# A change to a kernel

A Trainium2 kernel in raw Bass. Each change is traced through the code before it is run; then its result is given, and at the end why.

## The inputs

From the reference program:

~~~python
D_MODEL = 1024
BATCH = 1
SEQ = 512
DEPTH = 1
CTX_LEN = 256
GRID_W = 64
EPS = 1e-6
DN_HEADS = 8
DN_DK = 128
DN_DV = 128
DN_QK = DN_HEADS * DN_DK
DN_V = DN_HEADS * DN_DV
DN_CONV = 3
DN_CHUNK = 64
ATTN_HEADS = 8
ATTN_KV_HEADS = 2
ATTN_GROUP = ATTN_HEADS // ATTN_KV_HEADS
ATTN_DH = 128
ATTN_Q = ATTN_HEADS * ATTN_DH
ATTN_KV = ATTN_KV_HEADS * ATTN_DH
Q_BLOCK = 128
ROPE_THETA = 10000.0
ROPE_FREQS = ATTN_DH // 4
FFN_HIDDEN = 2816
FFN_RES_WEIGHT = 0.5
N_MOD = 9
IN_SIZES = (2 * DN_QK + DN_V, DN_V, 4 * DN_HEADS, ATTN_Q, 2 * ATTN_KV, 2 * D_MODEL)
IN_W = 2 * DN_QK + DN_V + DN_V + 4 * DN_HEADS + ATTN_Q + 2 * ATTN_KV + 2 * D_MODEL
kernel_name = 'hybrid_deltanet_gqa_macaron_prefix_block'
_drawn_inputs = setup_inputs
def setup_inputs(seed: int = 0) -> dict:
    key = jax.random.key(seed)
    ks = jax.random.split(key, 28)
    f32 = jnp.float32
    def nrm(i, shape, std):
        return std * jax.random.normal(ks[i], shape, f32)
    def gain(i, shape):
        return 1.0 + 0.1 * jax.random.normal(ks[i], shape, f32)
    dt = jnp.exp(jax.random.uniform(ks[15], (DEPTH, 2, DN_HEADS), f32, math.log(1e-3), math.log(1e-1)))
    return {
        'x': nrm(0, (BATCH, SEQ, D_MODEL), 1.0),
        'c': nrm(1, (BATCH, D_MODEL), 1.0),
        'ctx': nrm(2, (BATCH, CTX_LEN, D_MODEL), 1.0),
        'c_ctx': nrm(3, (D_MODEL,), 1.0),
        'w_mod': nrm(4, (DEPTH, D_MODEL, N_MOD * D_MODEL), 0.5 * D_MODEL ** -0.5),
        'b_mod': nrm(5, (DEPTH, N_MOD * D_MODEL), 0.01),
        'ffn1_pre': gain(6, (DEPTH, D_MODEL)),
        'ffn1_post': gain(7, (DEPTH, D_MODEL)),
        'ffn1_w_gu': nrm(8, (DEPTH, D_MODEL, 2 * FFN_HIDDEN), D_MODEL ** -0.5),
        'ffn1_w_down': nrm(9, (DEPTH, FFN_HIDDEN, D_MODEL), FFN_HIDDEN ** -0.5),
        'mix_pre': gain(10, (DEPTH, D_MODEL)),
        'mix_post': gain(11, (DEPTH, D_MODEL)),
        'w_in': nrm(12, (DEPTH, D_MODEL, IN_W), D_MODEL ** -0.5),
        'dn_conv': nrm(13, (DEPTH, DN_CONV, 2 * DN_QK + DN_V), DN_CONV ** -0.5),
        'dn_a_log': jnp.log(jax.random.uniform(ks[14], (DEPTH, 2, DN_HEADS), f32, 1.0, 16.0)),
        'dn_dt_bias': dt + jnp.log(-jnp.expm1(-dt)),
        'dn_out_norm': gain(16, (DEPTH, DN_DV)),
        'w_dn_out': nrm(17, (DEPTH, DN_V, D_MODEL), DN_V ** -0.5),
        'attn_q_norm': gain(18, (DEPTH, ATTN_DH)),
        'attn_k_norm': gain(19, (DEPTH, ATTN_DH)),
        'w_attn_out': nrm(20, (DEPTH, ATTN_Q, D_MODEL), ATTN_Q ** -0.5),
        'w_out': nrm(21, (DEPTH, D_MODEL, D_MODEL), D_MODEL ** -0.5),
        'ffn2_pre': gain(22, (DEPTH, D_MODEL)),
        'ffn2_post': gain(23, (DEPTH, D_MODEL)),
        'ffn2_w_gu': nrm(24, (DEPTH, D_MODEL, 2 * FFN_HIDDEN), D_MODEL ** -0.5),
        'ffn2_w_down': nrm(25, (DEPTH, FFN_HIDDEN, D_MODEL), FFN_HIDDEN ** -0.5),
    }
def setup_inputs(seed=0):
    import zlib
    import numpy as np
    out = dict(_drawn_inputs(seed))
    spreads = {}
    factors = {'b_mod': 3.823,
     'ffn1_post': 3.426,
     'attn_q_norm': 8.0,
     'attn_k_norm': 8.0,
     'ffn2_pre': 2.87,
     'ffn2_post': 3.91,
     'dn_out_norm': 3.493}
    for name, (base, spread) in spreads.items():
        noise = np.random.default_rng([zlib.crc32(name.encode()), seed]).standard_normal(out[name].shape)
        drawn = base * np.exp(spread * noise) if base else spread * noise
        out[name] = jnp.asarray(drawn.astype(out[name].dtype))
    for name, factor in factors.items():
        out[name] = (out[name] * factor).astype(out[name].dtype)
    return out
~~~

## The kernel

This version passes the check below. Parts that the changes do not touch are left out, as marked.

~~~python
import numpy as np
import concourse.bass as bass
from concourse import mybir
from concourse.alu_op_type import AluOpType as ALU
from contextlib import ExitStack
ACT = mybir.ActivationFunctionType
AX = mybir.AxisListType
F32 = mybir.dt.float32
F32R = mybir.dt.float32r
P = 128
D = 1024
KT = D // P
CTX, SEQ = 256, 512
T = CTX + SEQ
NC_CTX, NC_X = CTX // P, SEQ // P
NCH = NC_CTX + NC_X
EPS = 1e-6
H = 8
HKV = 2
DH = 128
HID = 2816 // P
# ... lines 22 to 26 left out
B_Q = B_KV + 5
B_DN = B_Q + H
# ... lines 29 to 35 left out
V_BMOD = 48
# ... lines 37 to 39 left out
G_CONV, G_BETA, G_GC, G_BEG, G_KD, G_DCY = 0, 9, 21, 33, 45, 57
NG = 69
class Blk:
    def __init__(self, base, it, j):
        at = base + j
        self.n = at + it * 4
        self.raw = at % RING
        self.pair = at % 2
        self.turn = at // 2 + it * 2
        self.load = at // RING + it
        self.base, self.it, self.j = base, it, j
    def ahead(self, d):
        return Blk(self.base, self.it, self.j + d)
def build(nc, W, WMOD, XT, VEC, CONV, CA, CB, OUT, XS, stop=None, dbg=None):
    ctx = ExitStack()
    with ctx:
# ... lines 56 to 63 left out
        h_hi = at("h_hi", 32, [KT, T], F32R)
        h_lo = at("h_lo", 56, [KT, T], F32R)
# ... lines 66 to 71 left out
        gall = at("gall", 85, [H, NG])
        cb = at("cb", 87.5, [14 * P + 2 * SEQ])
        w_mod = at("w_mod", 87.5, [2, KT, P])
        ident, ones, tri_ge, tri_le, swap = (ca[:, i, :] for i in range(5))
# ... lines 76 to 113 left out
        d_t = at("d_t", 138, [2, NCH, P])
        d_r = at("d_r", 144, [2, NCH, P])
# ... lines 116 to 118 left out
        d_rs = at("d_rs", 168, [SEQ + T])
        d_at = at("d_at", 174, [2, NC_X, P])
        d_qd = at("d_qd", 178, [2, NC_X, P])
# ... lines 122 to 124 left out
        d_c = at("d_c", 188, [3, T + 2])
        d_up = at("d_up", 197.125, [T + 4])
        d_z = at("d_z", 200.25, [SEQ])
# ... lines 128 to 130 left out
        hc = at("hc", 206.25, [NG])
# ... lines 132 to 141 left out
        ps = ctx.enter_context(nc.psum_tensor("ps", [P, 8, 512], F32))
        S = {}
        def s(name):
            if name not in S:
                S[name] = sem(name)
            return S[name]
        w_loaded = [s(f"w_loaded{i}") for i in range(RING)]
        wmod_loaded = [s(f"wmod_loaded{i}") for i in range(2)]
        psum_read = [s(f"psum_read{i}") for i in range(2)]
        segs_all = [(0, CTX, 0), (CTX, T, 1)]
        segs_x = [(CTX, T, 1)]
        def bank(blk, seg):
            b = 2 * blk.pair + seg
            return ps[:, b, 0:(CTX, SEQ)[seg]]
# ... lines 156 to 160 left out
        def loop(eng, iters, body, peel=False):
            if iters - peel > 0:
                with eng.Fori(0, iters - peel, 1) as it:
                    body(it)
            if peel:
                body(iters - 1)
        def all_read(eng, blocks):
            for p_ in range(2):
                eng.wait_ge(psum_read[p_], (blocks + 1 - p_) // 2 + 1)
# ... lines 170 to 184 left out
        def _(sp):
# ... lines 186 to 188 left out
            sp.dma_start(gall[:, :, 0:9], CONV).then_inc(s("conv_loaded"), 16)
# ... lines 190 to 211 left out
        def _(g):
            g.sem_inc(psum_read[0], 1)
            g.sem_inc(psum_read[1], 1)
            g.sem_inc(s("g_ready"), 1)
            g.sem_inc(s("o_at"), 1)
            g.sem_inc(s("head_done"), 1)
# ... lines 218 to 244 left out
            g.wait_ge(s("o_at"), H + 1)
            g.memset(d_up[:], 0.0).then_inc(s("d_up0"), 1)
            def bc(x):
                return x.unsqueeze(2).to_broadcast([P, x.shape[1], P])
            def head(h):
                g.wait_ge(s("d_e1"), h * 2 + 2)
                g.tensor_tensor(d_t[:, 1], d_t[:, 1], bc(hc[:, G_BETA + 6:G_BETA + 12]), ALU.mult).then_inc(s("d_eb1"), 1)
                def level(lv):
                    g.tensor_tensor(d_s[lv % 2][:, 1], d_l[:, 1], masks[:, 1, lv, :].unsqueeze(1).to_broadcast([P, NCH, P]),
                                    ALU.mult).then_inc(s("lvl1"), 1)
# ... lines 255 to 257 left out
                for d in range(2):
                    g.wait_ge(s("d_am"), h * 2 + (d + 1))
                    tri = (tri_le, tri_ge)[d]
                    g.tensor_tensor(d_at[:, d], d_at[:, d], tri.unsqueeze(1).to_broadcast([P, NC_X, P]),
                                    ALU.mult).then_inc(s("d_at"), 1)
                for lv in range(2, LEVELS):
# ... lines 264 to 267 left out
                    if lv == 2:
                        for d in range(2):
                            g.wait_ge(s("d_qe"), h * 2 + (d + 1))
                            g.tensor_tensor(d_qd[:, d], d_qd[:, d],
                                            d_c[:, 0, CTX + 2:T + 2].rearrange("p (c n) -> p c n", c=NC_X),
                                            ALU.mult).then_inc(s("d_qd"), 1)
                        g.wait_ge(s("d_tokc"), h * 2 + 2)
                    if lv in (3, 4):
                        d = lv - 3
                        g.tensor_tensor(d_kd[:, d], d_ktok[:], bc(hc[:, G_KD + 6 * d:G_KD + 6 * d + 6]),
                                        ALU.mult).then_inc(s("d_kd"), 1)
                for d in range(2):
                    g.wait_ge(s(f"lvl{d}"), h * 7 + 7)
                    g.tensor_tensor(d_l[:, d], d_vtok[:], bc(hc[:, G_BETA + 6 * d:G_BETA + 6 * d + 6]),
                                    ALU.mult).then_inc(s("d_kbvb"), 1)
                g.wait_ge(s("sv_q"), h * 28 + 24)
                g.tensor_tensor(d_s[1][:, 1], d_ktok[:], bc(hc[:, G_BEG + 6:G_BEG + 12]), ALU.mult).then_inc(s("d_kbvb"), 1)
# ... lines 285 to 288 left out
            g.wait_ge(s("gemm_done"), B_OUT + KT)
# ... lines 290 to 292 left out
        def _(a):
            zero, one, eps, eps_q = (small[:, i:i + 1] for i in range(4))
            def split(b):
                a.wait_ge(w_loaded[b.raw], (b.load + 1) * 16)
                a.activation(w_hi[:, b.pair], raw[:, b.raw], ACT.Copy).then_inc(s("w_hi"), 1)
            def step(b):
                a.wait_ge(s("gemm_done"), b.n + 1)
                if not (isinstance(b.n, int) and b.n + 2 >= NBLK):
                    split(b.ahead(2))
            def read_out(b, dst, seg_list, func=ACT.Copy):
                for lo, hi, sg_ in seg_list:
                    last = a.activation(dst(lo, hi), bank(b, sg_), func)
                last.then_inc(psum_read[b.pair], 1)
            def sumsq(r, src, lo):
# ... lines 307 to 312 left out
                for l, h_, sg_ in segs:
                    last = a.activation(n_rs[:, l:h_], ps[:, 4 + sg_, 0:h_ - l], ACT.Ln, bias=eps, scale=1.0 / D)
                last.then_inc(s("ln_ready"), 1)
                a.wait_ge(s("ln_ready"), r + 1)
                a.activation(n_rs[:, lo:T], n_rs[:, lo:T], ACT.Exp, scale=-0.5).then_inc(s("rstd"), 1)
            def pre_norm(r, p, lo):
                sumsq(r, lambda k: X[:, k, lo:T], lo)
                mi = (0, 3, 6)[p]
                for k in range(KT):
                    a.wait_ge(s("nrm_ready"), KT * p + k + 1)
                    for l, h_, sg_ in (segs_all if lo == 0 else segs_x):
                        last = a.activation(h_hi[:, k, l:h_], n_t[:, k % 2, l:h_], ACT.Identity,
                                            bias=mod[:, 8 * mi + k, sg_:sg_ + 1], scale=drv[:, 2 * p, k, sg_:sg_ + 1])
                    last.then_inc(s("h_rounded"), 1)
            def ffn(i, b0, seg_list, peel_last):
                lo = seg_list[0][0]
                for kind, b, n, c, hid in ffn_parts(b0):
                    last_part = peel_last and kind == "down" and c == 2
                    def up(it):
                        for j in range(4):
                            blk = Blk(b, it, j)
                            step(blk)
                            if j % 2 == 0:
                                read_out(blk, lambda l, h_: sg[:, l:h_], seg_list, ACT.Silu)
                            else:
                                a.wait_ge(psum_read[blk.pair], blk.turn + 2)
                                p_ = it * 2 + j // 2
                                a.activation(g_hi[:, bass.ds(p_, 1), lo:T].rearrange("p a n -> p (a n)"), gt[:, lo:T],
                                             ACT.Copy).then_inc(s("g_rounded"), 1)
                    def down(it):
                        for j in range(4):
                            blk = Blk(b, it, j)
                            step(blk)
                            if c == 0:
                                read_out(blk, lambda l, h_: Y[:, bass.ds(it * 4 + j, 1), l:h_].rearrange("p a n -> p (a n)"),
                                         seg_list)
                    loop(a, n // 4, up if kind == "up" else down, last_part)
            a.wait_ge(s("small_set"), 1)
            a.wait_ge(s("tables_loaded"), 16)
            a.activation(silc[:], vec[:, V_C:V_C + 2 * KT].rearrange("p (k c) -> p k c", c=2), ACT.Silu).then_inc(s("silc"), 1)
            split(Blk(0, 0, 0))
            split(Blk(0, 0, 1))
            a.wait_ge(s("x_loaded"), 16)
            pre_norm(0, 0, 0)
            ffn(0, B_FFN1, segs_all, False)
# ... lines 358 to 363 left out
            def item_norm(n, width):
                a.activation(a_sq[:, 0:width], a_raw[:, 0:width], ACT.Square).then_inc(s("at_sq"), 1)
                a.wait_ge(s("at_ss"), n + 1)
                if width == T:
                    a.activation(a_rs[:, 0:CTX], ps[:, 4, 0:CTX], ACT.Ln, bias=eps, scale=1.0 / DH)
                    a.activation(a_rs[:, CTX:T], ps[:, 5, 0:SEQ], ACT.Ln, bias=eps, scale=1.0 / DH).then_inc(s("at_ln"), 1)
                else:
                    a.activation(a_rs[:, 0:SEQ], ps[:, 4, 0:SEQ], ACT.Ln, bias=eps, scale=1.0 / DH).then_inc(s("at_ln"), 1)
                a.wait_ge(s("at_ln"), n + 1)
                a.activation(a_rs[:, 0:width], a_rs[:, 0:width], ACT.Exp, scale=-0.5).then_inc(s("at_rs"), 1)
            for j in range(2):
# ... lines 375 to 379 left out
                a.wait_ge(psum_read[blk.pair], blk.turn + 2)
                item_norm(j, T)
            for j in range(2, 4):
# ... lines 383 to 389 left out
                a.activation(a_v[:, :, j - 2, :].rearrange("p (b c) n -> p b c n", b=2),
                             ps[:, 6:8, 0:384].rearrange("p b (c n) -> p b c n", c=3), ACT.Copy).then_inc(s("at_vc"), 1)
# ... lines 392 to 394 left out
            a.wait_ge(psum_read[blk.pair], blk.turn + 2)
            a.activation(bt[0:16, 0, :], ba[0:16, :], ACT.Exp, scale=-1.0).then_inc(s("ba_e"), 1)
            a.activation(small[32:48, 8:9], vec[32:48, V_ALOG:V_ALOG + 1], ACT.Exp).then_inc(s("ba_e"), 1)
            a.wait_ge(s("ba_abs"), 2)
            a.activation(bt[32:48, 0, :], bt[32:48, 0, :], ACT.Exp, scale=-1.0).then_inc(s("ba_e"), 1)
# ... lines 400 to 402 left out
            a.activation(bgt[:, 1, :], bgt[:, 0, :], ACT.Exp).then_inc(s("ba_x"), 1)
# ... lines 404 to 408 left out
            a.activation(bgt[:, 2, :], bgt[:, 2, :], ACT.Exp).then_inc(s("ba_x"), 1)
            a.wait_ge(s("x_spilled"), 16)
            def q_rstd(n, sl):
                a.wait_ge(s("at_ss"), n + 3)
                a.activation(q_rs[sl], ps[:, 4 + sl, 0:SEQ], ACT.Ln, bias=eps, scale=1.0 / DH).then_inc(s("at_ln"), 1)
                a.wait_ge(s("at_ln"), n + 3)
                a.activation(q_rs[sl], q_rs[sl], ACT.Exp, scale=-0.5).then_inc(s("at_rs"), 1)
            def queries(it):
                for j in range(4):
# ... lines 418 to 421 left out
                    a.activation(q_raw[j % 2], bank(blk, 1), ACT.Copy).then_inc(psum_read[blk.pair], 1)
                    a.wait_ge(psum_read[blk.pair], blk.turn + 2)
# ... lines 424 to 428 left out
            a.wait_ge(s("gall"), 1)
            a.wait_ge(s("at_rot"), H + 2)
            def heads(it):
                a.wait_ge(s("o_at"), it * 4 + 1)
                a.activation(a_vc[:], a_v[:, :, bass.ds(it, 1), :].rearrange("p c a n -> p (c a) n"),
                             ACT.Copy).then_inc(s("at_vcur"), 1)
# ... lines 435 to 445 left out
                for i in range(16):
                    t = i % 4
                    a.wait_ge(s("at_max"), it * 16 + (i + 1))
                    a.activation(a_p[:, i % 2, :].rearrange("p (b n) -> p b n", b=2),
                                 ps[:, 4 + 2 * (i % 2):6 + 2 * (i % 2), 0:384],
                                 ACT.Exp, bias=a_m[:, 1, t:t + 1], scale=DH ** -0.5,
                                 accum_out=a_m[:, 2, t:t + 1]).then_inc(s("at_p"), 1)
                    if i:
                        evac_pt(i - 1)
                    if i >= 4 and t == 2:
                        out_head(i // 4 - 1)
                evac_pt(15)
                out_head(3)
# ... lines 459 to 503 stand in the diff
                        a.wait_ge(s("sv_q"), h * 28 + 4 * lv + gr + 1)
                        a.activation(d_q[:, d, 3 * hf:3 * hf + 3].rearrange("p c n -> p (c n)"), ps[:, 4 + gr, 0:384],
                                     ACT.Copy).then_inc(s("sv_qc"), 1)
                for gr in range(4):
                    d, hf = gr // 2, gr % 2
                    a.wait_ge(s("uw"), h * 4 + gr + 1)
                    a.activation(d_q[:, d, 3 * hf:3 * hf + 3].rearrange("p c n -> p (c n)"), ps[:, 4 + gr, 0:384],
                                 ACT.Copy).then_inc(s("u_c"), 1)
                a.wait_ge(s("sc_o"), h * 8 + 8)
                a.activation(d_o[:], ps[:, 0, :], ACT.Copy).then_inc(s("od_copy"), 1)
                a.wait_ge(s("od_sum"), h + 1)
                a.activation(d_sq[:, 0:SEQ], d_o[:], ACT.Square).then_inc(s("od_sq"), 1)
                a.wait_ge(s("od_ss"), h + 1)
                a.activation(d_rs[:, 0:SEQ], ps[:, 2, :], ACT.Ln, bias=eps, scale=1.0 / DH).then_inc(s("d_ln"), 1)
# ... lines 518 to 524 stand in the diff
            for src, dst in ((o_dn, odn_hi), (o_at, oat_hi)):
                a.activation(dst[:], src[:], ACT.Copy).then_inc(s("o_rounded"), 1)
            def merge(it):
                for j in range(4):
                    blk = Blk(B_MERGE, it, j)
                    step(blk)
                    dst = (m_a[:], m_s[:, 0, :], m_b[:], m_s[:, 1, :])[j]
# ... lines 532 to 535 left out
                    read_out(blk, lambda l, h_: dst, segs_x, ACT.Sigmoid if j % 2 else ACT.Copy)
                a.wait_ge(s("merged"), it + 2)
                a.activation(m_hi[:, bass.ds(it, 1), :].rearrange("p a n -> p (a n)"), m_b[:], ACT.Copy).then_inc(s("m_rounded"), 1)
# ... lines 539 to 544 left out
            a.wait_ge(s("gemm_done"), B_OUT)
# ... lines 546 to 554 left out
        def _(v):
            def split(b):
                v.wait_ge(s("w_hi"), b.n + 1)
                v.tensor_tensor(w_lo[:, b.pair], raw[:, b.raw], w_hi[:, b.pair].bitcast(F32), ALU.subtract)\
                 .then_inc(s("w_split"), 1)
            def step(b):
                if not (isinstance(b.n, int) and b.n + 2 >= NBLK):
                    split(b.ahead(2))
            def mod_out(u, slot):
                v.wait_ge(s("mod_mm"), u + 1)
                if isinstance(u, int):
                    dst, bias = mod[:, u, :], vec[:, V_BMOD + u:V_BMOD + u + 1]
                else:
                    dst = mod[:, bass.ds(u, 1), :].rearrange("p a c -> p (a c)")
                    bias = vec[:, bass.ds(u + V_BMOD, 1)]
                v.tensor_scalar(dst, ps[:, 6 + slot, 0:2], bias, None, ALU.add).then_inc(s("mod_out"), 1)
# ... lines 571 to 585 left out
            def pre_norm(r, p, lo):
# ... lines 587 to 596 left out
                for k in range(KT):
                    v.tensor_tensor(n_t[:, k % 2, lo:T], X[:, k, lo:T], n_rs[:, lo:T], ALU.mult).then_inc(s("nrm_ready"), 1)
# ... lines 599 to 610 left out
            def post_norm(r, p, lo):
                rstd(r, lo)
                v.wait_ge(s("h_ready"), KT * (p + 1))
                for k in range(KT):
                    if k >= 2:
                        v.wait_ge(s("x_new"), KT * p + k - 1)
                    v.tensor_tensor(n_t[:, k % 2, lo:T], Y[:, k, lo:T], n_rs[:, lo:T], ALU.mult).then_inc(s("yn"), 1)
                    v.wait_ge(s("yn"), KT * p + k + 1)
                    for l, h_, sg_ in (segs_all if lo == 0 else segs_x):
                        last = v.scalar_tensor_tensor(X[:, k, l:h_], n_t[:, k % 2, l:h_], drv[:, 2 * p + 1, k, sg_:sg_ + 1],
                                                      X[:, k, l:h_], ALU.mult, ALU.add)
                    last.then_inc(s("x_new"), 1)
                v.wait_ge(s("x_new"), KT * (p + 1))
            def ffn(i, b0, seg_list, peel_last, mod_from=None):
                lo = seg_list[0][0]
                u0 = mod_from
                pairs = i * HID
                ys = 2 * KT * i
                for kind, b, n, c, hid in ffn_parts(b0):
                    last_part = peel_last and kind == "down" and c == 2
                    def up(it, b=b, hid=hid, u0=u0):
                        for j in range(4):
                            blk = Blk(b, it, j)
                            step(blk)
                            if j % 2:
                                v.wait_ge(s("gemm_done"), blk.n + 1)
                                v.wait_ge(psum_read[1 - blk.pair], blk.ahead(-1).turn + 2)
                                v.wait_ge(s("g_ready"), it * 2 + (pairs + hid + j // 2 + 1))
                                for l, h_, sg_ in seg_list:
                                    last = v.tensor_tensor(gt[:, l:h_], sg[:, l:h_], bank(blk, sg_), ALU.mult)
                                last.then_inc(psum_read[blk.pair], 1)
                                p_ = it * 2 + j // 2
                                v.wait_ge(s("g_rounded"), it * 2 + (pairs + hid + j // 2 + 1))
                                v.tensor_tensor(g_lo[:, bass.ds(p_, 1), lo:T].rearrange("p a n -> p (a n)"), gt[:, lo:T],
                                                g_hi[:, bass.ds(p_, 1), lo:T].rearrange("p a n -> p (a n)").bitcast(F32),
                                                ALU.subtract).then_inc(s("g_ready"), 1)
                            if u0 is not None:
                                mod_out(it * 4 + (u0 + j), j % 2)
                    def down(it, b=b, c=c, u0=u0):
                        for j in range(4):
                            blk = Blk(b, it, j)
                            step(blk)
                            if c:
                                v.wait_ge(s("gemm_done"), blk.n + 1)
                                yk = Y[:, bass.ds(it * 4 + j, 1), :].rearrange("p a n -> p (a n)")
                                for l, h_, sg_ in seg_list:
                                    last = v.tensor_tensor(yk[:, l:h_], yk[:, l:h_], bank(blk, sg_), ALU.add)
                                last.then_inc(psum_read[blk.pair], 1)
                            if u0 is not None and j % 2:
                                mod_out(it * 2 + (u0 + j // 2), j // 2)
                    if kind == "down" and c:
                        all_read(v, b - 2 * FCH[c])
                    loop(v, n // 4, up if kind == "up" else down, last_part)
                    if u0 is not None:
                        u0 += n if kind == "up" else n // 2
                all_read(v, b0 + N_FFN)
            zero, one, eps, eps_q = (small[:, i:i + 1] for i in range(4))
            v.memset(zero, 0.0)
            v.memset(one, 1.0)
            v.memset(eps, EPS)
            v.memset(eps_q, EPS * DH).then_inc(s("small_set"), 1)
            v.wait_ge(s("tables_loaded"), 16)
            split(Blk(0, 0, 0))
            split(Blk(0, 0, 1))
# ... lines 675 to 679 left out
            loop(v, 7, mod_pair_out)
# ... lines 681 to 696 left out
            def item(n, width, gain, dst_x, dst_c=None, bufs=(a_raw, a_rs, a_n), bk=6):
# ... lines 698 to 708 left out
                v.tensor_tensor(a_t2[:], ps[:, bk, :], rope_s, ALU.mult).then_inc(s("at_t2"), 1)
# ... lines 710 to 719 left out
            v.wait_ge(psum_read[blk.pair], blk.turn + 2)
# ... lines 721 to 723 left out
            v.scalar_tensor_tensor(bt[32:48, 0, :], ba[32:48, :], -1.0, ba[32:48, :], ALU.mult, ALU.max).then_inc(s("ba_abs"), 1)
# ... lines 725 to 731 left out
            v.tensor_scalar(bx[32:48, :], bt[32:48, 1, :], small[32:48, 8:9], -1.0, ALU.mult, ALU.mult).then_inc(s("ba_bx"), 1)
# ... lines 733 to 758 left out
            last.then_inc(s("gall"), 1)
# ... lines 760 to 771 left out
            def heads(it):
# ... lines 773 to 779 left out
                for i in range(16):
# ... lines 781 to 785 left out
                    v.tensor_scalar(a_m[:, 1, t:t + 1], a_m[:, 0, t:t + 1], -DH ** -0.5, None, ALU.mult)\
# ... lines 787 to 789 left out
                normalise(15)
            loop(v, 2, heads)
            if stop == "at":
                return
            def bc(x):
# ... lines 795 to 807 stand in the diff
                    c = d_c[:, j, lo:]
                    tap = [hc[:, 3 * j + i:3 * j + i + 1] for i in range(3)]
                    v.tensor_scalar(c, d_up[:, lo:lo + n], tap[0], None, ALU.mult).then_inc(s("tap"), 1)
                    v.wait_ge(s("tap"), h * 6 + 2 * j + 1)
# ... lines 812 to 832 stand in the diff
                    v.tensor_tensor(d_s[lv % 2][:, 0], d_l[:, 0], masks[:, 0, lv, :].unsqueeze(1).to_broadcast([P, NCH, P]),
                                    ALU.mult).then_inc(s("lvl0"), 1)
                for d in range(2):
                    v.wait_ge(s(f"d_eb{d}"), h + 1)
                    v.wait_ge(s("d_kk"), h + 1)
                    v.tensor_tensor(d_l[:, d].rearrange("p (b c) n -> p b (c n)", b=2),
                                    d_t[:, d].rearrange("p (b c) n -> p b (c n)", b=2), ps[:, 4:6, 0:384], ALU.mult)\
                     .then_inc(s("d_l"), 1)
                v.wait_ge(s("d_l"), h * 2 + 1)
                level(0)
                for d in range(2):
# ... lines 844 to 849 stand in the diff
                level(1)
                for gr in range(4):
                    d, hf = gr // 2, gr % 2
                    v.wait_ge(s("sv_q"), h * 28 + gr + 1)
                    v.tensor_tensor(d_r[:, d, 3 * hf:3 * hf + 3], ident.unsqueeze(1).to_broadcast([P, 3, P]),
                                    ps[:, 4 + gr, 0:384].rearrange("p (c n) -> p c n", c=3), ALU.subtract)\
# ... lines 856 to 858 left out
                for lv in range(1, LEVELS):
                    for gr in range(4):
                        d, hf = gr // 2, gr % 2
                        v.wait_ge(s("sv_d"), h * 24 + 4 * (lv - 1) + gr + 1)
                        r_ = half(d_r[:, d, 3 * hf:3 * hf + 3], lv, 1 - d)
# ... lines 864 to 866 left out
                        v.tensor_tensor(r_, r_, halves(ps[:, 4 + gr, 0:192], lv), ALU.subtract).then_inc(s("sv_r"), 1)
                    if lv + 2 < LEVELS:
                        level(lv + 2)
                    elif lv == LEVELS - 2:
                        v.wait_ge(s("d_tokc"), h * 2 + 2)
                        v.tensor_tensor(d_s[1][:, 0], d_ktok[:], bc(hc[:, G_BEG:G_BEG + 6]), ALU.mult).then_inc(s("d_kb0"), 1)
# ... lines 873 to 878 left out
                for t in range(NCH):
                    for d in range(2):
                        c = ORDER[d][t]
                        if t:
                            v.wait_ge(s("sc_w"), h * 10 + 2 * (t - 1) + d + 1)
                            v.tensor_tensor(d_vn[:, d], d_q[:, d, c], ps[:, 4 + d, 0:P], ALU.subtract).then_inc(s("sc_v"), 1)
                    if t < NCH - 1:
                        for d in range(2):
                            c = ORDER[d][t]
                            v.wait_ge(s("sc_s"), h * 10 + 2 * t + d + 1)
                            if t == 0:
                                v.tensor_copy(d_st[:, d], ps[:, 6 + d, 0:P]).then_inc(s("sc_st"), 1)
# ... lines 891 to 896 stand in the diff
                v.scalar_tensor_tensor(d_o[:], d_o[:], vec[:, V_DN:V_DN + 1], d_rs[:, 0:SEQ], ALU.mult, ALU.mult)\
                 .then_inc(s("od_v"), 1)
# ... lines 899 to 905 stand in the diff
                v.wait_ge(s("o_rounded"), i + 1)
                v.tensor_tensor(lo[:], src[:], hi[:].bitcast(F32), ALU.subtract).then_inc(s("o_split"), 1)
            v.wait_ge(s("o_split"), 2)
            v.sem_inc(s("merged"), 1)
            def merge(it):
                for j in range(4):
                    blk = Blk(B_MERGE, it, j)
                    step(blk)
                    if j % 2:
                        v.wait_ge(psum_read[blk.pair], blk.turn + 2)
                        v.wait_ge(psum_read[1 - blk.pair], blk.ahead(-1).turn + 2)
                        m = (m_a, m_b)[j // 2]
                        v.tensor_tensor(m[:], m[:], m_s[:, j // 2, :], ALU.mult).then_inc(s("gated"), 1)
# ... lines 919 to 935 left out
        def _(pe):
            def mm(out, lhsT, rhs, start=True, stop=True):
                return pe.matmul(out, lhsT, rhs, start=start, stop=stop)
            def gemm(b, hi, lo, seg_list, kt=KT, off=0, ready=None):
                pe.wait_ge(s("w_split"), b.n + 1)
                pe.wait_ge(psum_read[b.pair], b.turn + 1)
                for k in range(kt):
                    if ready is not None:
                        pe.wait_ge(s("h_ready"), ready + k + 1)
                    for i, (w, x) in enumerate(((w_hi, hi), (w_hi, lo), (w_lo, hi))):
                        for l, h_, sg_ in seg_list:
                            last = mm(bank(b, sg_), w[:, b.pair, k, :], x[:, k, l - off:h_ - off],
                                      k == 0 and i == 0, k == kt - 1 and i == 2)
                last.then_inc(s("gemm_done"), 1)
# ... lines 950 to 997 left out
            for j in range(2):
# ... lines 999 to 1001 left out
                mm(ps[:, 5, 0:SEQ], ones, a_sq[:, CTX:T]).then_inc(s("at_ss"), 1)
# ... lines 1003 to 1005 left out
                mm(ps[:, 6, :], swap, a_n[:, 0:SEQ]).then_inc(s("at_swap"), 1)
            pe.wait_ge(s("at_rot"), 2)
            for j in range(2, 4):
                blk = Blk(B_KV, 0, j)
                gemm(blk, h_hi, h_lo, segs_all)
                pe.wait_ge(psum_read[blk.pair], blk.turn + 2)
# ... lines 1012 to 1025 left out
            mm(ps[:, 6, 96:192], ones, bg[:, :, 32:48]).then_inc(s("ba_sum"), 1)
            pe.wait_ge(s("ba_x"), 3)
            def queries(it):
                def q_sum(j):
                    n = it * 4 + j
                    pe.wait_ge(s("at_sq"), n + 3)
                    mm(ps[:, 4 + j % 2, :], ones, q_sq[j % 2]).then_inc(s("at_ss"), 1)
                def q_swap(j):
                    n = it * 4 + j
                    pe.wait_ge(s("at_nrm"), n + 3)
                    mm(ps[:, 6 + j % 2, :], swap, q_n[j % 2]).then_inc(s("at_swap"), 1)
# ... lines 1037 to 1046 left out
            pe.wait_ge(s("at_rot"), H + 2)
            def heads(it):
# ... lines 1049 to 1061 left out
                for i in range(16):
# ... lines 1063 to 1066 left out
                    for c in range(NCH):
                        last = pe.transpose(ps[:, c // 3, P * (c % 3):P * (c % 3) + P],
                                            a_p[:, i % 2, P * c:P * c + P], ident)
# ... lines 1070 to 1072 left out
                    if t == 3:
# ... lines 1074 to 1077 left out
                            pe.wait_ge(s("o_at"), it * 4 + j)
                        for c in range(NCH):
                            last = mm(ps[:, 2 + j % 2, :], a_vc[:, c], a_pt[j % 2][:, c], c == 0, c == NCH - 1)
                        last.then_inc(s("at_pv"), 1)
            loop(pe, 2, heads)
# ... lines 1083 to 1118 stand in the diff
                    d, hf = gr // 2, gr % 2
                    pe.wait_ge(s(f"lvl{d}"), h * 7 + 1)
# ... lines 1121 to 1127 stand in the diff
                        pe.wait_ge(s(f"lvl{d}"), h * 7 + lv + 1)
                        pe.wait_ge(s("sv_r"), h * 28 + 4 * (lv - 1) + gr + 1)
                        for i in range(3):
                            last = mm(ps[:, 4 + gr, P * i:P * i + P], d_s[lv % 2][:, d, 3 * hf + i], d_r[:, d, 3 * hf + i])
                        last.then_inc(s("sv_q"), 1)
                    for gr in range(4):
                        d, hf = gr // 2, gr % 2
                        pe.wait_ge(s("sv_qc"), h * 24 + 4 * (lv - 1) + gr + 1)
                        q3, t3 = (half(x[:, d, 3 * hf:3 * hf + 3], lv, o) for x, o in ((d_q, 1 - d), (d_t, d)))
                        for i in range(3):
                            last = mm(ps[:, 4 + gr, 64 * i:64 * i + 64], d_t[:, d, 3 * hf + i], q3[:, i])
# ... lines 1139 to 1155 left out
                pe.wait_ge(s("d_qd"), h * 2 + 2)
                pe.wait_ge(s("d_at"), h * 2 + 2)
                for t in range(NCH):
                    if t:
                        for d in range(2):
                            pe.wait_ge(s("sc_st"), h * 10 + 2 * (t - 1) + d + 1)
                            mm(ps[:, 4 + d, 0:P], d_t[:, d, ORDER[d][t]], d_st[:, d]).then_inc(s("sc_w"), 1)
                    for d in range(2):
                        c = ORDER[d][t]
                        vn = d_q[:, d, c]
                        if t:
                            vn = d_vn[:, d]
                            if c >= NC_CTX:
                                mm(ps[:, d, P * (c - NC_CTX):P * (c - NC_CTX) + P], d_st[:, d], d_qd[:, d, c - NC_CTX], True, False)
                            pe.wait_ge(s("sc_v"), h * 10 + 2 * (t - 1) + d + 1)
                        if t < NCH - 1:
                            mm(ps[:, 6 + d, 0:P], d_kd[:, d, c], vn).then_inc(s("sc_s"), 1)
# ... lines 1173 to 1181 stand in the diff
            def merge(it):
                for j in range(4):
                    hi, lo, off = ((odn_hi, odn_lo, CTX), (h_hi, h_lo, 0), (oat_hi, oat_lo, CTX), (h_hi, h_lo, 0))[j]
                    gemm(Blk(B_MERGE, it, j), hi, lo, segs_x, off=off)
            loop(pe, KT, merge)
            pe.wait_ge(s("m_ready"), KT)
            def out_proj(it):
                for j in range(4):
                    gemm(Blk(B_OUT, it, j), m_hi, m_lo, segs_x, off=CTX)
            loop(pe, KT // 4, out_proj)
# ... lines 1192 to 1226 left out
def _ffn_blocks(w_gu, w_down):
    gu = _tiles(w_gu)
    out, hid = [], 0
    for n in FCH:
        pair = np.stack([gu[hid:hid + n], gu[HID + hid:HID + hid + n]], 1)
# ... lines 1232 to 1234 left out
def layout(i):
# ... lines 1236 to 1255 left out
    conv = i["dn_conv"][0].reshape(3, 3, H, P).transpose(3, 2, 1, 0).reshape(P, H, 9)
# ... lines 1257 to 1270 left out
~~~

## The check

Each version is built for the chip and then run in the instruction-level simulator with its race detector on. The run must end, and the outputs must be finite and agree with the reference within bounds. A version can fail by a data race, a semaphore race, a deadlock, NaN or inf, wrong values, a read of memory that it has not written, or a refusal by the build. The simulator fills memory that was never written with NaN and refuses most reads of bytes that still belong to an earlier tile.

## Change 1, to the kernel above

~~~diff
--- before.py
+++ after.py
@@ -459,45 +459,51 @@
             loop(a, 2, heads)
             if stop == "at":
                 return
-            def dn_head(h):
+            def take(b):
+                a.wait_ge(s("gemm_done"), b.n + 1)
+                if b.j:
+                    a.wait_ge(s("conv"), b.it * 3 + b.j)
+                    a.activation(d_up[:, 1:CTX + 1], bank(b, 0), ACT.Copy)
+                a.activation(d_up[:, CTX + 3:T + 3], bank(b, 1), ACT.Copy).then_inc(psum_read[b.pair], 1)
+                split(b.ahead(2))
+            def dn_head(h, last):
                 b = [Blk(B_DN, h, j) for j in range(4)]
-                step(b[0])
-                a.wait_ge(s("head_done"), h + 1)
-                a.activation(d_up[:, CTX + 3:T + 3], bank(b[0], 1), ACT.Copy).then_inc(psum_read[b[0].pair], 1)
-                for j in (1, 2):
-                    step(b[j])
-                    a.wait_ge(s("conv"), h * 3 + j)
-                    a.activation(d_up[:, 1:CTX + 1], bank(b[j], 0), ACT.Copy)
-                    a.activation(d_up[:, CTX + 3:T + 3], bank(b[j], 1), ACT.Copy).then_inc(psum_read[b[j].pair], 1)
-                step(b[3])
-                a.activation(d_z[:], bank(b[3], 1), ACT.Silu).then_inc(psum_read[b[3].pair], 1)
-                a.activation(d_c[:, 0, CTX + 2:], d_c[:, 0, CTX + 2:], ACT.Silu)
-                a.activation(d_c[:, 1, 0:CTX], d_c[:, 1, 0:CTX], ACT.Silu)
-                a.activation(d_c[:, 1, CTX + 2:], d_c[:, 1, CTX + 2:], ACT.Silu).then_inc(s("d_silu"), 1)
-                a.wait_ge(s("conv"), h * 3 + 3)
-                a.activation(d_c[:, 2, :], d_c[:, 2, :], ACT.Silu).then_inc(s("d_silu"), 1)
-                a.wait_ge(s("d_silu"), h * 2 + 1)
+                take(b[0])
+                for d in range(2):
+                    a.wait_ge(s("d_mn"), h * 4 + 2 * d + 1)
+                    a.activation(d_t[:, d], d_t[:, d], ACT.Exp).then_inc(s("d_e1"), 1)
+                    a.wait_ge(s("d_mn"), h * 4 + 2 * d + 2)
+                    a.activation(d_r[:, d, 0:NC_X], d_r[:, d, 0:NC_X], ACT.Exp, scale=-1.0).then_inc(s("d_e2"), 1)
+                    a.activation(d_qd[:, d, 0], ps[:, 4 + 2 * d, 2 * P:3 * P], ACT.Exp)
+                    a.activation(d_qd[:, d, 1:NC_X].rearrange("p c n -> p (c n)"), ps[:, 5 + 2 * d, 0:384], ACT.Exp)\
+                     .then_inc(s("d_qe"), 1)
+                take(b[1])
+                a.activation(d_c[:, 0, CTX + 2:], d_c[:, 0, CTX + 2:], ACT.Silu).then_inc(s("d_silu"), 1)
+                a.wait_ge(s("d_silu"), h * 3 + 1)
                 a.activation(d_sq[:, 0:SEQ], d_c[:, 0, CTX + 2:], ACT.Square)
+                a.wait_ge(s("conv"), h * 3 + 2)
+                a.activation(d_c[:, 1, :], d_c[:, 1, :], ACT.Silu).then_inc(s("d_silu"), 1)
+                a.wait_ge(s("d_silu"), h * 3 + 2)
                 a.activation(d_sq[:, SEQ:SEQ + CTX], d_c[:, 1, 0:CTX], ACT.Square)
                 a.activation(d_sq[:, SEQ + CTX:], d_c[:, 1, CTX + 2:], ACT.Square).then_inc(s("d_sq"), 1)
+                take(b[2])
                 a.wait_ge(s("d_ss"), h + 1)
                 a.activation(d_rs[:, 0:SEQ], ps[:, 4, :], ACT.Ln, bias=eps_q, scale=float(DH))
                 a.activation(d_rs[:, SEQ:SEQ + CTX], ps[:, 5, 0:CTX], ACT.Ln, bias=eps)
                 a.activation(d_rs[:, SEQ + CTX:], ps[:, 6, :], ACT.Ln, bias=eps).then_inc(s("d_ln"), 1)
                 a.wait_ge(s("d_ln"), h * 2 + 1)
                 a.activation(d_rs[:], d_rs[:], ACT.Exp, scale=-0.5).then_inc(s("d_rstd"), 1)
+                a.wait_ge(s("conv"), h * 3 + 3)
+                a.activation(d_c[:, 2, :], d_c[:, 2, :], ACT.Silu).then_inc(s("d_silu"), 1)
+                a.wait_ge(s("gemm_done"), b[3].n + 1)
+                a.wait_ge(s("head_done"), h + 1)
+                a.activation(d_z[:], bank(b[3], 1), ACT.Silu).then_inc(psum_read[b[3].pair], 1)
                 for i, dst in enumerate((d_ktok, d_vtok)):
                     a.wait_ge(s("d_tok"), h * 2 + (i + 1))
-                    a.activation(dst[:].rearrange("p (b c) n -> p b (c n)", b=2), ps[:, 2 * i:2 * i + 2, 0:384], ACT.Copy)\
+                    a.activation(dst[:].rearrange("p (b c) n -> p b (c n)", b=2), ps[:, 2 - 2 * i:4 - 2 * i, 0:384], ACT.Copy)\
                      .then_inc(s("d_tokc"), 1)
-                for d in range(2):
-                    a.wait_ge(s("d_mn"), h * 4 + 2 * d + 1)
-                    a.activation(d_t[:, d], d_t[:, d], ACT.Exp).then_inc(s("d_e1"), 1)
-                    a.wait_ge(s("d_mn"), h * 4 + 2 * d + 2)
-                    a.activation(d_r[:, d, 0:NC_X], d_r[:, d, 0:NC_X], ACT.Exp, scale=-1.0).then_inc(s("d_e2"), 1)
-                    a.activation(d_qd[:, d, 0], ps[:, 2 * d, 2 * P:3 * P], ACT.Exp)
-                    a.activation(d_qd[:, d, 1:NC_X].rearrange("p c n -> p (c n)"), ps[:, 2 * d + 1, 0:384], ACT.Exp)\
-                     .then_inc(s("d_qe"), 1)
+                    if i == 0:
+                        split(b[3].ahead(2))
                 for lv in range(1, LEVELS):
                     for gr in range(4):
                         d, hf = gr // 2, gr % 2
@@ -518,7 +524,9 @@
                 a.wait_ge(s("d_ln"), h * 2 + 2)
                 a.activation(d_rs[:, 0:SEQ], d_rs[:, 0:SEQ], ACT.Exp, scale=-0.5).then_inc(s("od_rstd"), 1)
             a.wait_ge(s("d_up0"), 1)
-            loop(a, H, dn_head)
+            with a.Fori(0, H - 1, 1) as h:
+                dn_head(h, False)
+            dn_head(H - 1, True)
             if stop == "dn":
                 return
             a.wait_ge(s("head_done"), H + 1)
@@ -795,13 +803,11 @@
                 return x.unsqueeze(2).to_broadcast([P, x.shape[1], P])
             v.wait_ge(s("gall"), 1)
             v.wait_ge(s("d_up0"), 1)
-            def dn_head(h):
+            def tables(h):
+                v.tensor_copy(hc[:], gall[:, bass.ds(h, 1), :].rearrange("p a n -> p (a n)")).then_inc(s("hc"), 1)
+            def dn_head(h, last):
                 b = [Blk(B_DN, h, j) for j in range(4)]
-                v.wait_ge(s("head_done"), h + 1)
-                v.tensor_copy(hc[:], gall[:, bass.ds(h, 1), :].rearrange("p a n -> p (a n)")).then_inc(s("hc"), 1)
-                v.wait_ge(s("hc"), h + 1)
-                for j in range(3):
-                    step(b[j])
+                def conv(j):
                     v.wait_ge(psum_read[b[j].pair], b[j].turn + 2)
                     lo = CTX + 2 if j == 0 else 0
                     n = T + 2 - lo
@@ -812,21 +818,25 @@
                     v.scalar_tensor_tensor(c, d_up[:, lo + 1:lo + 1 + n], tap[1], c, ALU.mult, ALU.add).then_inc(s("tap"), 1)
                     v.wait_ge(s("tap"), h * 6 + 2 * j + 2)
                     v.scalar_tensor_tensor(c, d_up[:, lo + 2:lo + 2 + n], tap[2], c, ALU.mult, ALU.add).then_inc(s("conv"), 1)
-                step(b[3])
-                v.wait_ge(s("d_rstd"), h + 1)
-                v.tensor_tensor(d_c[:, 0, CTX + 2:], d_c[:, 0, CTX + 2:], d_rs[:, 0:SEQ], ALU.mult)
-                v.tensor_tensor(d_c[:, 1, 0:CTX], d_c[:, 1, 0:CTX], d_rs[:, SEQ:SEQ + CTX], ALU.mult)
-                v.tensor_tensor(d_c[:, 1, CTX + 2:], d_c[:, 1, CTX + 2:], d_rs[:, SEQ + CTX:], ALU.mult).then_inc(s("d_qk"), 1)
+                    step(b[j])
+                v.wait_ge(s("hc"), h + 1)
+                conv(0)
                 for d in range(2):
                     v.wait_ge(s("d_row"), h * 2 + (d + 1))
                     v.tensor_tensor(d_q[:, d].rearrange("p (b c) n -> p b c n", b=2),
                                     hc[:, G_GC + 6 * d:G_GC + 6 * d + 6].rearrange("p (b c) -> p b c", b=2)
                                     .unsqueeze(3).to_broadcast([P, 2, 3, P]),
-                                    ps[:, 2 * d:2 * d + 2, 0:384].rearrange("p b (c n) -> p b c n", c=3), ALU.subtract)\
+                                    ps[:, 4 + 2 * d:6 + 2 * d, 0:384].rearrange("p b (c n) -> p b c n", c=3), ALU.subtract)\
                      .then_inc(s("d_diff"), 1)
                     v.wait_ge(s("d_diff"), h * 2 + (d + 1))
                     v.tensor_scalar(d_t[:, d], d_q[:, d], 0.0, None, ALU.min).then_inc(s("d_mn"), 1)
                     v.tensor_scalar(d_r[:, d, 0:NC_X], d_q[:, d, NC_CTX:], 0.0, None, ALU.max).then_inc(s("d_mn"), 1)
+                conv(1)
+                conv(2)
+                v.wait_ge(s("d_rstd"), h + 1)
+                v.tensor_tensor(d_c[:, 1, 0:CTX], d_c[:, 1, 0:CTX], d_rs[:, SEQ:SEQ + CTX], ALU.mult)
+                v.tensor_tensor(d_c[:, 1, CTX + 2:], d_c[:, 1, CTX + 2:], d_rs[:, SEQ + CTX:], ALU.mult).then_inc(s("d_qk"), 1)
+                v.tensor_tensor(d_c[:, 0, CTX + 2:], d_c[:, 0, CTX + 2:], d_rs[:, 0:SEQ], ALU.mult).then_inc(s("d_qk"), 1)
                 v.wait_ge(s("d_e1"), h * 2 + 1)
                 v.tensor_tensor(d_t[:, 0], d_t[:, 0], bc(hc[:, G_BETA:G_BETA + 6]), ALU.mult).then_inc(s("d_eb0"), 1)
                 def level(lv):
@@ -844,6 +854,7 @@
                     v.wait_ge(s("d_e2"), h * 2 + (d + 1))
                     v.tensor_tensor(d_at[:, d].rearrange("p c n -> p (c n)"), d_r[:, d, 0:NC_X].rearrange("p c n -> p (c n)"),
                                     ps[:, 6, :], ALU.mult).then_inc(s("d_am"), 1)
+                step(b[3])
                 for d in range(2):
                     v.wait_ge(s(f"lvl{d}"), h * 7 + 1)
                     v.tensor_tensor(d_t[:, d], ident.unsqueeze(1).to_broadcast([P, NCH, P]), d_s[0][:, d], ALU.subtract)
@@ -891,6 +902,9 @@
                             else:
                                 v.scalar_tensor_tensor(d_st[:, d], d_st[:, d], hc[:, G_DCY + 6 * d + c:G_DCY + 6 * d + c + 1],
                                                        ps[:, 6 + d, 0:P], ALU.mult, ALU.add).then_inc(s("sc_st"), 1)
+                if not last:
+                    v.wait_ge(s("sc_st"), h * 10 + 10)
+                    tables(h + 1)
                 v.wait_ge(s("od_copy"), h + 1)
                 v.tensor_tensor(d_o[:], d_o[:], ps[:, 1, :], ALU.add).then_inc(s("od_sum"), 1)
                 v.wait_ge(s("od_rstd"), h + 1)
@@ -899,7 +913,10 @@
                 v.wait_ge(s("od_v"), h + 1)
                 v.tensor_tensor(o_dn[:, bass.ds(h, 1), :].rearrange("p a n -> p (a n)"), d_o[:], d_z[:], ALU.mult)\
                  .then_inc(s("head_done"), 1)
-            loop(v, H, dn_head)
+            tables(0)
+            with v.Fori(0, H - 1, 1) as h:
+                dn_head(h, False)
+            dn_head(H - 1, True)
             if stop == "dn":
                 return
             for i, (src, hi, lo) in enumerate(((o_dn, odn_hi, odn_lo), (o_at, oat_hi, oat_lo))):
@@ -1083,36 +1100,44 @@
             if stop == "at":
                 return
             pe.wait_ge(s("o_at"), H + 1)
-            def dn_head(h):
-                pe.wait_ge(s("head_done"), h + 1)
-                for j in range(4):
-                    gemm(Blk(B_DN, h, j), h_hi, h_lo, segs_x if j in (0, 3) else segs_all)
+            def dn_gemm(h, j):
+                gemm(Blk(B_DN, h, j), h_hi, h_lo, segs_x if j in (0, 3, 4) else segs_all)
+            def dn_head(h, last):
+                b = [Blk(B_DN, h, j) for j in range(4)]
+                pe.wait_ge(s("hc"), h + 1)
+                for d in range(2):
+                    for c in range(NCH):
+                        g_ = hc[:, G_GC + 6 * d + c:G_GC + 6 * d + c + 1]
+                        last_ = mm(ps[:, 4 + 2 * d + c // 3, P * (c % 3):P * (c % 3) + P], g_.to_broadcast([P, P]), ident)
+                    last_.then_inc(s("d_row"), 1)
+                dn_gemm(h, 1)
+                dn_gemm(h, 2)
                 pe.wait_ge(s("d_sq"), h + 1)
+                pe.wait_ge(s("d_qe"), h * 2 + 2)
                 mm(ps[:, 4, :], ones, d_sq[:, 0:SEQ])
                 mm(ps[:, 5, 0:CTX], ones, d_sq[:, SEQ:SEQ + CTX])
                 mm(ps[:, 6, :], ones, d_sq[:, SEQ + CTX:]).then_inc(s("d_ss"), 1)
-                pe.wait_ge(s("d_qk"), h + 1)
+                dn_gemm(h, 3)
                 off = [c * P + (2 if c >= NC_CTX else 0) for c in range(NCH)]
-                for i in range(2):
-                    if i == 1:
-                        pe.wait_ge(s("d_silu"), h * 2 + 2)
+                def tokens(i):
                     for c in range(NCH):
-                        last = pe.transpose(ps[:, 2 * i + c // 3, P * (c % 3):P * (c % 3) + P],
-                                            d_c[:, 1 + i, off[c]:off[c] + P], ident)
-                    last.then_inc(s("d_tok"), 1)
+                        last_ = pe.transpose(ps[:, 2 - 2 * i + c // 3, P * (c % 3):P * (c % 3) + P],
+                                             d_c[:, 1 + i, off[c]:off[c] + P], ident)
+                    last_.then_inc(s("d_tok"), 1)
+                pe.wait_ge(s("d_qk"), h * 2 + 1)
                 for c in range(NCH):
                     kc = d_c[:, 1, off[c]:off[c] + P]
                     mm(ps[:, 4 + c // 3, P * (c % 3):P * (c % 3) + P], kc, kc)
+                pe.wait_ge(s("d_qk"), h * 2 + 2)
                 for c in range(NC_X):
-                    last = mm(ps[:, 6, P * c:P * c + P], d_c[:, 1, off[c + NC_CTX]:off[c + NC_CTX] + P],
-                              d_c[:, 0, off[c + NC_CTX]:off[c + NC_CTX] + P])
-                last.then_inc(s("d_kk"), 1)
-                for d in range(2):
-                    pe.wait_ge(s("d_tokc"), h * 2 + (d + 1))
-                    for c in range(NCH):
-                        g_ = hc[:, G_GC + 6 * d + c:G_GC + 6 * d + c + 1]
-                        last = mm(ps[:, 2 * d + c // 3, P * (c % 3):P * (c % 3) + P], g_.to_broadcast([P, P]), ident)
-                    last.then_inc(s("d_row"), 1)
+                    last_ = mm(ps[:, 6, P * c:P * c + P], d_c[:, 1, off[c + NC_CTX]:off[c + NC_CTX] + P],
+                               d_c[:, 0, off[c + NC_CTX]:off[c + NC_CTX] + P])
+                last_.then_inc(s("d_kk"), 1)
+                pe.wait_ge(psum_read[b[2].pair], b[2].turn + 2)
+                tokens(0)
+                pe.wait_ge(psum_read[b[3].pair], b[3].turn + 2)
+                pe.wait_ge(s("d_silu"), h * 3 + 3)
+                tokens(1)
                 pe.wait_ge(s("d_l"), h * 2 + 2)
                 pe.wait_ge(s("d_am"), h * 2 + 2)
                 for gr in range(4):
@@ -1121,7 +1146,7 @@
                     for i in range(3):
                         last = pe.transpose(ps[:, 4 + gr, P * i:P * i + P], d_s[0][:, d, 3 * hf + i], ident)
                     last.then_inc(s("sv_q"), 1)
-                pe.wait_ge(s("d_qe"), h * 2 + 2)
+                pe.wait_ge(s("d_tokc"), h * 2 + 2)
                 for lv in range(1, LEVELS):
                     for gr in range(4):
                         d, hf = gr // 2, gr % 2
@@ -1173,9 +1198,14 @@
                         if c >= NC_CTX:
                             mm(ps[:, d, P * (c - NC_CTX):P * (c - NC_CTX) + P], vn, d_at[:, d, c - NC_CTX], False, True)\
                                 .then_inc(s("sc_o"), 1)
+                if not last:
+                    dn_gemm(h, 4)
                 pe.wait_ge(s("od_sq"), h + 1)
                 mm(ps[:, 2, :], ones, d_sq[:, 0:SEQ]).then_inc(s("od_ss"), 1)
-            loop(pe, H, dn_head)
+            dn_gemm(0, 0)
+            with pe.Fori(0, H - 1, 1) as h:
+                dn_head(h, False)
+            dn_head(H - 1, True)
             if stop == "dn":
                 return
             pe.wait_ge(s("o_split"), 2)
~~~

### Trace

1. The diff by hunk.
 - ACT: `step` becomes `take` (d_up, banks, `psum_read`, `split`). The exponentials move before the key/value work and read banks 4..7. `d_silu` now counts 3 per head. Token copies swap bank pairs. The loop is peeled at H-1.
 - DVE: `head_done` wait dropped; `hc` is filled by `tables(0)` and, after the scan, by `tables(h + 1)`. `conv(j)` is a helper. `d_diff` reads banks 4..7. `d_qk` counts 2. `step(b[3])` moves after `d_am`.
 - PE: block 0 of each head is issued ahead, by `dn_gemm(0, 0)` and by `dn_gemm(h, 4)` under `if not last:`. `d_row` goes first, into banks 4..7. Tokens use banks 2,3 then 0,1. `d_qe` and `d_tokc` waits move.

2. ACT `take` and the block arithmetic. `Blk(B_DN, h, 4)` has the n, pair and turn of `Blk(B_DN, h + 1, 0)`, since n = at + 4·it and turn = at//2 + 2·it. `split(b.ahead(2))` rewrites `w_hi` of the same pair after `gemm_done` ≥ b.n+1. For j = 1, 2 the d_up overwrite waits for `conv` 3h+1, 3h+2; for j = 0 the previous head already waited for 3h+3. This closes, provided each gemm really is issued.

3. Exponentials moved early. Could ACT and DVE meet in one bank? DVE reads banks 4,5 for d=0 and ACT reads them after `d_mn`, which DVE increments after its wait on `d_diff`; at that time DVE is on banks 6,7. The Trainium skill's page on PSUM makes any two engines in one bank and quadrant a collision; here the banks differ. PE overwrites 4..6 after `d_qe` 2h+2. Closed.

4. `d_qe` is now signalled before query normalisation. Does GpSimd read `d_c[:, 0, ...]` too soon? Before `d_qd` it waits for `d_am` 2h+1 and 2h+2; DVE issues `d_am` after `d_kk`, and PE issues that after `d_qk` 2h+2. Closed by `g.wait_ge(s("d_am"), ...)`.

5. Counts. `d_silu`: three increments, waits 3h+1, 3h+2, 3h+3. `d_qk`: two, waits 2h+1 and 2h+2. `sc_st`: t = 0..4 times two = 10, matching h*10 + 10 before `tables(h + 1)`; so hc is not overwritten while `G_DCY` is in use. GpSimd's hc reads feed products that the scan consumes; the exact PE waits lie in left-out lines.

6. Removed `head_done` waits. d_z is written by ACT after `a.wait_ge(s("head_done"), h + 1)`. `d_rs` is rewritten after `d_ss`, which lies behind this head's `conv`, hence behind DVE's wait on the previous `od_v`. Closed.

7. Token banks. tokens(0) writes banks 2,3 and waits on b[2]; tokens(1) writes 0,1 and waits on b[3]. This needs B_DN odd; the constants are left out, but the chosen waits agree with odd. ACT reads `ps[:, 2 - 2 * i:4 - 2 * i]`, the same pairs. Consistent.

8. The prefetch guard on PE. Is `last` still the flag at `if not last:`? The function is `def dn_head(h, last)`. Several inner handles were renamed `last_`, and the `last` inside `gemm` is that function's own local. But two lines inside `dn_head` keep the old name: `last = pe.transpose(ps[:, 4 + gr, ...], d_s[0][:, d, 3 * hf + i], ident)` and, in the level loop, `last = mm(ps[:, 4 + gr, P * i:P * i + P], d_s[lv % 2]...)`. Both are in the body of `dn_head` and rebind the parameter. They run while the body is being traced, before the guard. At the guard `last` is an instruction handle, on which `.then_inc` was called; as an ordinary object it is true, so `not last` is False. `dn_gemm(h, 4)` is emitted for no head, neither in the Fori body nor in the peeled trip. On DVE the printed `dn_head` lines do not rebind `last`, so `tables(h + 1)` remains.

9. Head 0 by hand, counting gemms from its block 0 as n0. `dn_gemm(0, 0)` plus blocks 1, 2, 3 bring `gemm_done` to n0+4. ACT's waits n0+1 .. n0+4 are met and the head finishes.

10. Head 1. Its block 0 is n0+4 and is never multiplied. PE passes `hc` ≥ 2, issues `d_row`, then block 1: w_split ≥ n0+6 is reached because `step(b[2])` and `step(b[3])` of head 0 split both blocks. `gemm_done` becomes n0+5, so ACT's `take(b[0])` passes on the wrong gemm and copies stale bank 3. That releases `psum_read` for block 2; its gemm makes n0+6 and lets `take(b[1])` pass. `d_sq` follows, PE issues `d_ss` and block 3: `gemm_done` = n0+7, and `take(b[2])` passes.

11. Then ACT reaches `a.wait_ge(s("gemm_done"), b[3].n + 1)`, which is n0+8. PE has finished its three gemms of head 1 and, after `d_kk` and tokens(0), waits at `pe.wait_ge(psum_read[b[3].pair], b[3].turn + 2)`. That increment comes only from ACT's d_z activation, behind the n0+8 wait. PE has no earlier gemm left to raise the count. ACT and PE wait for each other for ever.

12. Could something else be reported before? The shifted waits make ACT later than each gemm it reads, so banks 0..3 are not read while written. Block 0's weights of head 1 are split before the gemm of block 1, since w_split ≥ n0+6 covers n0+5; their overwrite is ordered. Bank 3 holds old finite data from head 0, so the stale query gives wrong but finite values and no output is reached. `gemm_done` is raised by PE alone, in order.

13. Forecast: the rebound `last` drops every prefetch of the next head's block 0, and the kernel hangs in head 1, on every schedule. Wrong values exist earlier but never reach the comparison.

Verdict before the run: it deadlocks (chance of passing: 3 in 100).

### Result

The version deadlocked.

~~~text
DeadlockException: Deadlock detected!
simulate(): machine quiescent with 6 timeline(s) still parked — deadlock:
  Core 0: ACT waits for PE, PE waits for ACT.
  The program has branches, so an instruction said to be still to come may never run.
  Core 0: ACT is stuck at I-1253 (EventSemaphore, just before kernel.py:500): gemm_done (Sem140) is 88 and must be >= 89. PE I-7061 (Matmult, kernel.py:955) adds 1 on each pass of its loop, and PE is stuck in that loop at I-9554; 37 more instructions would add to it.
  Core 0: PE is stuck at I-9554 (FusedRegOps, just before kernel.py:1124): psum_read0 (Sem106) is 45 and must be >= 46. ACT I-1209 (Activation, kernel.py:467) adds 1 on each pass of its loop, and ACT is stuck in that loop at I-1253; 21 more instructions would add to it.
  Core 0: PL is stuck at I-323 (EventSemaphore, just before kernel.py:253): sv_r (Sem132) is 28 and must be >= 32. DVE I-3549 (TensorTensor, kernel.py:865) adds 1 on each pass of its loop, and DVE is stuck in that loop at I-3534; 55 more instructions would add to it.
  Core 0: SP is stuck at I-9322 (FusedRegOps, just before kernel.py:195): w_split (Sem112) is 90 and must be >= 91. DVE I-3468 (TensorTensor, kernel.py:566) adds 1 on each pass of its loop, and DVE is stuck in that loop at I-3534; 41 more instructions would add to it.
  Core 0: DVE is stuck at I-3534 (TensorTensor, kernel.py:566): w_hi (Sem144) is 90 and must be >= 91. ACT I-1179 (Activation, kernel.py:297) adds 1 on each pass of its loop, and ACT is stuck in that loop at I-1253; 41 more instructions would add to it.
~~~

## Trying a fix

Steps 8 to 11 found this: `gemm_done` 88 of 89 is ACT's head 1 wait for `b[3]`, and `psum_read0` 45 of 46 is PE's. Renaming PE's flag leaves every `last` handle intact, including likely left-out `.then_inc` uses; DVE and ACT print no such slip.

~~~diff
--- before.py
+++ after.py
@@ -1103,5 +1103,5 @@
             def dn_gemm(h, j):
                 gemm(Blk(B_DN, h, j), h_hi, h_lo, segs_x if j in (0, 3, 4) else segs_all)
-            def dn_head(h, last):
+            def dn_head(h, final):
                 b = [Blk(B_DN, h, j) for j in range(4)]
                 pe.wait_ge(s("hc"), h + 1)
@@ -1199,5 +1199,5 @@
                             mm(ps[:, d, P * (c - NC_CTX):P * (c - NC_CTX) + P], vn, d_at[:, d, c - NC_CTX], False, True)\
                                 .then_inc(s("sc_o"), 1)
-                if not last:
+                if not final:
                     dn_gemm(h, 4)
                 pe.wait_ge(s("od_sq"), h + 1)
~~~

With `final` untouched, heads 0 to 6 each issue `dn_gemm(h, 4)`, so every head has four gemms and `gemm_done` matches ACT's waits. The prefetch writes bank 3 after `take(b[2])` and `d_tokc`, while `od_ss` uses bank 2; its weights come from `step(b[2])`. The risk is a race the hang concealed, now that heads overlap, perhaps on `hc` or in GpSimd's left-out lines. The printed orderings close, so a pass is likely. Chance of passing: 87 in 100.

The patched version passed the check.

The run confirms that the rename cures the hang and that the prefetch, now emitted for heads 0 to 6, brings no fault the check finds; the patched version was not run on a chip. No wait is added and no part of the change is given up. The waits of Pool behind the concealed-race risk lie partly in left-out lines, so there the pass speaks, not a reading. Renaming the rebinding lines instead would also reach left-out `.then_inc` lines.

## Why change 1 failed

The deciding rule is Python scoping, read from the code: a parameter is an ordinary local name, and any assignment in the same body rebinds it before a later test. In the version before the change PE's `dn_head(h)` had no such parameter and no guard, so rebinding `last` was harmless. The missing instructions are missing from the program itself, so a chip would hang too (not run).

The trace in hindsight. Step 8 decided it, and steps 9 to 11 give the pair of waits that hang. With ACT's wait for 89 as n0+8, n0 is 81. Step 7 rested on B_DN, whose base B_KV is left out; the message confirms odd, since block 3 of head 1 waits on `psum_read0`. Step 5 rested partly on left-out PE waits, and the patched version passed with them as they stand. The stale query copy of step 10 follows from the same missing gemm, so the patched version lacks it. Step 8 is wrong in its count of two rebinding lines: a third printed line of the level loop, `last = mm(ps[:, 4 + gr, 64 * i:64 * i + 64], d_t[:, d, 3 * hf + i], q3[:, i])`, rebinds the name as well, which leaves its conclusion as it was.

To carry over. When a build-time flag becomes a parameter of a long kernel body, check every assignment to that name between the signature and the test, the unchanged lines included, since a rebound handle is true as an ordinary object and can silently drop instructions guarded by `not`, or keep those guarded by the flag itself.
